# A change to a kernel

A Trainium2 kernel in Tile for eight cores. Each change is traced through the code before it is run; then its result is given, and at the end why.

## The inputs

From the reference program:

~~~python
D_MODEL = 1024
BATCH = 1
SEQ = 1024
DEPTH = 1
EPS = 1e-6
SSM_WIDTH = 512
SSM_GROUP = 16
SSM_GROUPS = SSM_WIDTH // SSM_GROUP
SSM_STATE = 64
DT_MIN = 1e-3
DT_MAX = 1e-1
NSA_HEADS = 8
NSA_KV_HEADS = 2
GQA_RATIO = NSA_HEADS // NSA_KV_HEADS
HEAD_DIM = 64
NSA_WIDTH = NSA_HEADS * HEAD_DIM
KV_WIDTH = NSA_KV_HEADS * HEAD_DIM
CMP_LEN = 32
CMP_STRIDE = 16
CMP_HIDDEN = 256
SLC_LEN = 64
N_SEL = 16
N_LOCAL = 2
WINDOW = 512
Q_BLOCK = 128
BIG = 1e4
REL_BUCKETS = 32
REL_MAX_DIST = 128
D_FF = -(-8 * D_MODEL // (3 * 256)) * 256
IN_SIZES = [SSM_WIDTH, NSA_WIDTH] + [KV_WIDTH] * 6 + [3 * NSA_HEADS, 2 * D_MODEL]
IN_COLS = sum(IN_SIZES)
IN_SPLITS = [int(v) for v in np.cumsum(IN_SIZES)[:-1]]
kernel_name = "hybrid_s5_nsa_gated_block"
~~~

The reference program's inputs, by name, type and shape, before any split over the cores:

~~~text
x: bfloat16 [1, 1024, 1024]
norm_mix_g: bfloat16 [1, 1024]
w_in: bfloat16 [1, 1024, 3864]
ssm_a_re: bfloat16 [1, 32, 64]
ssm_a_im: bfloat16 [1, 32, 64]
ssm_log_dt: bfloat16 [1, 32]
ssm_b_re: bfloat16 [1, 32, 64, 16]
ssm_b_im: bfloat16 [1, 32, 64, 16]
ssm_c_re: bfloat16 [1, 32, 16, 64]
ssm_c_im: bfloat16 [1, 32, 16, 64]
ssm_d: bfloat16 [1, 512]
ssm_w_glu: bfloat16 [1, 512, 512]
w_up_ssm: bfloat16 [1, 512, 1024]
cmp_pos_k: bfloat16 [1, 32, 64]
cmp_pos_v: bfloat16 [1, 32, 64]
cmp_w1_k: bfloat16 [1, 2048, 256]
cmp_w2_k: bfloat16 [1, 256, 64]
cmp_w1_v: bfloat16 [1, 2048, 256]
cmp_w2_v: bfloat16 [1, 256, 64]
rel_bias: bfloat16 [32, 8]
w_up_nsa: bfloat16 [1, 512, 1024]
w_out: bfloat16 [1, 1024, 1024]
norm_ffn_g: bfloat16 [1, 1024]
w_ffn_gate: bfloat16 [1, 1024, 2816]
w_ffn_up: bfloat16 [1, 1024, 2816]
w_ffn_down: bfloat16 [1, 2816, 1024]
norm_final_g: bfloat16 [1024]
~~~

## The kernel

This version passes the check below. Parts that the changes do not touch are left out, as marked.

~~~python
import math
import numpy as np
import ml_dtypes
import concourse.bass as bass
from concourse import mybir, replica_groups
BF = mybir.dt.bfloat16
F32 = mybir.dt.float32
AF = mybir.ActivationFunctionType
OP = mybir.AluOpType
AX = mybir.AxisListType
NEG = -1e30
TWO_PI = 2.0 * math.pi
MAGIC = 12582912.0
EPS = 1e-6
GROUPS = [list(range(8))]
SBUF_BYTES = 207 * 1024
S5_BYTES = 52 * 1024
def input_shard_spec():
    a = ("core_a", "core_b", "hbm")
    return {
        "x": (None, a, None),
        "ssm_a_re": (None, a, None),
        "ssm_a_im": (None, a, None),
        "ssm_log_dt": (None, a),
        "ssm_b_re": (None, a, None, None),
        "ssm_b_im": (None, a, None, None),
        "ssm_c_re": (None, a, None, None),
        "ssm_c_im": (None, a, None, None),
        "ssm_d": (None, a),
        "w_ffn_gate": (None, None, "hbm"),
        "w_ffn_up": (None, None, "hbm"),
        "w_ffn_down": (None, "hbm", None),
        "cmp_w1_k": (None, None, ("core_b", "hbm")),
        "cmp_w1_v": (None, None, ("core_b", "hbm")),
        "rel_bias": (None, a),
    }
def _bucket(d):
    n = np.maximum(d, 0)
    nf = np.maximum(n, 1).astype(np.float32)
    large = 16 + (np.log(nf / np.float32(16)) / np.float32(math.log(128 / 16)) * np.float32(16)).astype(np.int32)
    large = np.minimum(large, 31)
    return np.where(n < 16, n, large)
def _onehot(d):
    oh = np.zeros((33, d.size), np.float32)
    b = _bucket(d)
    ok = d >= 0
    oh[b[ok], np.nonzero(ok)[0]] += 1.0
    oh[31, ok] -= 1.0
    oh[32, ~ok] = 1.0
    return oh
def _bf(a):
    return np.ascontiguousarray(a).astype(ml_dtypes.bfloat16)
def kernel(tc, ins, outs):
    nc = tc.nc
    V, S, P, T, D = nc.vector, nc.scalar, nc.gpsimd, nc.tensor, nc.sync
    ar = np.arange(128)
    c_id = np.eye(128, dtype=np.float32)
    c_j = c_id[::-1]
    c_h4 = np.where(ar[:, None] + ar[None, :] > 127, 0.0, NEG).astype(np.float32)
    b_, c_ = ar // 16, ar % 16
    c_mask = (b_[None, :] + b_[:, None] >= 7).astype(np.float32)
    c_ad = ((b_[None, :] + b_[:, None] == 7) & (c_[None, :] == c_[:, None])).astype(np.float32)
    c_sel = np.zeros((128, 184), np.float32)
    for m in range(16):
        c_sel[m, 7 - m + 56] = 1.0
    c_sel[32, np.arange(184) - 56 > 7] = 1.0
    cst = np.concatenate([c_id, c_j, c_h4, c_mask, c_ad, c_sel], axis=1)
    c_w = np.zeros((128, 4, 240), np.float32)
    for g in range(4):
        for c in range(16):
            c_w[16 * g + c, g, 112 + c] = 1.0
    oh = np.concatenate([_onehot(np.arange(368) - 143), _onehot(255 - np.arange(384))], axis=1)
    d_cst = nc.inline_tensor(_bf(cst), name="c_cst")
    d_w = nc.inline_tensor(_bf(c_w.reshape(128, 960)), name="c_wsel")
    d_oh = nc.inline_tensor(_bf(oh), name="c_onehot")
    f_cst = np.zeros((128, 16 + 128 + 3), np.float32)
    f_cst[:, 0:16] = np.arange(16) - 7.0
    f_cst[:, 16:144] = np.arange(128) + 1.0
    f_cst[:, 144] = np.where(ar >= 64, 0.125, 1.0)
    f_cst[:, 145] = (ar == 0) * 1.0
    f_cst[:, 146] = (ar == 32) * 1.0
    d_f = nc.inline_tensor(f_cst, name="c_f32")
    with (
        tc.sbuf_pool(name="all", bufs=1) as kp,
        tc.tile_pool(name="dram", bufs=1, space=bass.MemoryType.DRAM) as dp,
        tc.psum_pool(name="psb", bufs=2) as pb,
        tc.psum_pool(name="pss", bufs=4) as pss,
    ):
        def big(nm):
            return pb.tile([128, 1024], F32, name=nm, tag="big")
        def sm(nm, dt=F32):
            return pss.tile([128, 512 if dt == F32 else 1024], dt, name=nm, tag="sm")
        plan = {"phase": 0.0, "s5": 0.0}
        arenas = {"main": (0, SBUF_BYTES - S5_BYTES, []), "s5": (SBUF_BYTES - S5_BYTES, SBUF_BYTES, [])}
        def room(shape, dt, arena="main"):
            lo_, hi_, tiles = arenas[arena]
            n = int(np.prod(shape[1:])) * (4 if dt == F32 else 2)
            n = (n + 31) // 32 * 32
            at = lo_
            for lo, hi in sorted((o, o + s_) for o, s_, e_ in tiles if e_ >= plan["s5" if arena == "s5" else "phase"]) + [(hi_, hi_)]:
                if lo - at >= n:
                    return at, n
                at = max(at, hi)
            return None, n
        def sb(shape, dt, nm, end=9, arena="main"):
            off, n = room(shape, dt, arena)
            assert off is not None, (nm, n, plan["phase"])
            arenas[arena][2].append((off, n, end))
            return kp.tile(shape, dt, name=nm, offset=off, tag="at_" + nm, bufs=1)
        def phase(p):
            plan["phase"] = p
        x = sb([128, 1024], BF, "x")
        kk = sb([128, 8, 3, 128], BF, "kk")
        vv = sb([128, 8, 131], BF, "vv")
        qq = sb([128, 8, 128], BF, "qq")
        uq = sb([64, 8, 128], BF, "uq")
        hg = sb([128, 8, 64], BF, "hg")
        z = sb([128, 8, 64], BF, "z")
        oall = sb([128, 8, 64], BF, "oall")
        with tc.collective(replica_groups=GROUPS, shared_outs=[t_[:] for t_ in (kk, vv, qq, uq, hg, z, oall)], sems=7) as cc:
            sems = list(cc.sems)
            def exchange(dst, src, **pattern):
                sem = sems.pop(0)
                inc = cc.remote_dma_broadcast_einops(dst, src, remote_sem=sem, **pattern)
                cc.wait_inc(sem, inc, acquire=[dst])
            def a2a(dst, src, pattern):
                exchange(dst, src, rearrange=pattern)
            order = tc.manual_schedule(engines={mybir.EngineType.PE, mybir.EngineType.DVE, mybir.EngineType.Activation, mybir.EngineType.Pool, mybir.EngineType.SP})
            order.__enter__()
            chain = []
            def bulk(out, in_, depth=2, after=None):
                d_ = D.dma_start(out=out, in_=in_)
                if after is not None:
                    tc.add_manual_dep(d_.ins, after.ins.name, mybir.DependencyInfo(mybir.DependencyClass.Sync, mybir.DependencyReason.DATA), reason="bulk start")
                if len(chain) >= depth:
                    tc.add_manual_dep(d_.ins, chain[-depth].ins.name, mybir.DependencyInfo(mybir.DependencyClass.Sync, mybir.DependencyReason.DATA), reason="bulk chain")
                chain.append(d_)
            idt = sb([128, 128], BF, "idt")
            D.dma_start(out=idt[:], in_=d_cst[:, 0:128])
            ident = idt[:]
            D.dma_start(out=x[:], in_=ins["x"][0])
            cstt = sb([128, 696], BF, "cstt")
            jmat = cstt[:, 0:128]
            h4 = cstt[:, 128:256]
            mask = cstt[:, 256:384]
            adm = cstt[:, 384:512]
            selc = cstt[:, 512:696]
            gmix = sb([128, 8], BF, "gmix")
            D.dma_start(out=gmix[:], in_=ins["norm_mix_g"][0].rearrange("(p k) -> p k", k=8))
            A4 = sb([4, 256], BF, "A4", 3.9)
            for t, nm in enumerate(["ssm_a_re", "ssm_a_im"]):
                D.dma_start(out=A4[:, 128 * t:128 * t + 128].rearrange("p (a n) -> p a n", a=2),
                            in_=bass.AP(ins[nm], 0, [[64, 4], [0, 2], [1, 64]]))
            CC = sb([64, 256], BF, "CC", 3.9)
            P.dma_start(out=CC[:, 64:192].rearrange("p (a n) -> p a n", a=2), in_=bass.AP(ins["ssm_c_im"], 0, [[64, 64], [0, 2], [1, 64]]))
            P.dma_start(out=CC[:].rearrange("p (a n) -> p a n", a=4)[:, 0:4:3], in_=bass.AP(ins["ssm_c_re"], 0, [[64, 64], [0, 2], [1, 64]]))
            ldt = sb([128, 4], BF, "ldt", 3.9)
            D.dma_start(out=ldt[:], in_=bass.AP(ins["ssm_log_dt"], 0, [[0, 128], [1, 4]]))
            fct = sb([128, 147], F32, "fct", 3.9)
            D.dma_start(out=fct[:], in_=d_f[:, :])
            ncst = fct[:, 0:16]
            jrow = fct[:, 16:144]
            wr = ins["w_in"][0].rearrange("(p k) n -> p k n", k=8)
            D.dma_start(out=cstt[:], in_=d_cst[:, 128:824])
            wkv = sb([128, 8, 792], BF, "wkv", 0)
            for k in range(0, 8, 2):
                D.dma_start(out=wkv[:, k:k + 2], in_=wr[:, k:k + 2, 1024:1816])
            Bs = sb([128, 4, 16], BF, "Bs", 3.9)
            Bx = sb([128, 4, 16], BF, "Bx", 3.9)
            bre = ins["ssm_b_re"][0].rearrange("g p c -> p g c")
            bim = ins["ssm_b_im"][0].rearrange("g p c -> p g c")
# ... lines 172 to 189 left out
            dvec = sb([128, 4], BF, "dvec", 3.9)
            mhalf = sb([128, 1], F32, "mhalf")
            V.memset(mhalf[:], -0.5)
            warm = sb([128, 1], F32, "warm")
            S.activation(warm[:], mhalf[:], AF.Exp)
            hpi = sb([128, 1], F32, "hpi", 4, arena="s5")
            V.memset(hpi[:], 0.5 * math.pi)
# ... lines 197 to 210 left out
            P.memset(Gs[:, :, 0:1], 0.0)
            def rstd_of(src, nm, junk):
                ss = sb([128, 1], F32, "ss_" + nm)
                S.activation(junk, src, AF.Square, accum_out=ss[:])
                ms = sb([128, 1], F32, "ms_" + nm)
                V.tensor_scalar(ms[:], ss[:], 1.0 / 1024, EPS, OP.mult, OP.add)
                r = sb([128, 1], F32, "r_" + nm)
                P.tensor_tensor(r[:], ms[:], mhalf[:], OP.pow)
                return r
            wselt = sb([64, 4, 240], BF, "wselt", 4)
# ... lines 221 to 232 left out
            d_gs = nc.inline_tensor(np.concatenate([np.tile(np.array([[1.0, 0.0]], np.float32), (4 * 128, 1)),
                                                    np.tile(np.array([[0.0, 1.0]], np.float32), (4 * 128, 1))]), name="c_gsel")
            pid = D.partition_id()
            D.dma_start(out=gsel[:], in_=d_gs[bass.ds(pid * 128, 128), :])
            wgr = ins["w_ffn_gate"][0].rearrange("(p k) n -> p k n", k=8)
            wur = ins["w_ffn_up"][0].rearrange("(p k) n -> p k n", k=8)
            wdr = ins["w_ffn_down"][0].rearrange("(m p) n -> p m n", p=128)
            wgu, wdt = [], []
            def load_gu(c):
                w_ = 384 if c < 3 else 256
                t_ = sb([128, 2, 8, w_], BF, "wgu%d" % c, 9, arena="s5")
                wgu.append(t_)
                for e, v_ in enumerate((wgr, wur)):
                    bulk(t_[:, e], v_[:, :, 384 * c:384 * c + w_])
            def load_d(c):
                n = 4 if c < 2 else 3
                t_ = sb([128, n, 1024], BF, "wd%d" % c, 9, arena="s5" if c == 0 else "main")
                wdt.append(t_)
                for e in range(0, n, 2):
                    f = min(e + 2, n)
                    bulk(t_[:, e:f], wdr[:, 4 * c + e:4 * c + f])
            def sf(shape, nm, dt=F32):
                return sb(shape, dt, nm, 4, arena="s5")
            s5v = {}
            def s5_setup():
                are, aim = lam[:, 0:4], lam[:, 4:8]
                sh3 = [128, 4, 16]
                def rnd(dst, src, E=V):
                    k_ = sf(list(dst.shape), "rk%d" % rnd.n)
                    rnd.n += 1
                    E.tensor_scalar(k_[:], src, MAGIC, None, OP.add)
                    E.tensor_scalar(k_[:], k_[:], MAGIC, None, OP.subtract)
                    E.tensor_tensor(dst, src, k_[:], OP.subtract)
                rnd.n = 0
                dt_ = sf([128, 4], "dt_")
# ... lines 268 to 273 left out
                th = sf([128, 4], "th")
                S.activation(th[:], xx[:], AF.Tanh, scale=0.5)
                yield
                f8 = sf([128, 4], "f8")
# ... lines 278 to 298 left out
                s1 = sf([128, 8], "s1")
                S.activation(sn[:, 0], ang[:, 0], AF.Sin, scale=TWO_PI)
                S.activation(sn[:, 1], ang[:, 1], AF.Sin, scale=-TWO_PI, bias=hpi[:])
                S.activation(s1[:], yr[:], AF.Sin, scale=TWO_PI)
                den = sf([128, 4], "den")
                t4 = sf([128, 4], "t4")
                V.tensor_tensor(den[:], are, are, OP.mult)
                V.tensor_tensor(t4[:], aim, aim, OP.mult)
                V.tensor_tensor(den[:], den[:], t4[:], OP.add)
                V.reciprocal(den[:], den[:])
                V.tensor_scalar(Bx[0:64].rearrange("p g c -> p (g c)"), Bx[0:64].rearrange("p g c -> p (g c)"), -1.0, None, OP.mult)
                yield
                R_ = sf(sh3, "R_", BF)
                I_ = sf(sh3, "I_", BF)
# ... lines 313 to 316 left out
                tjs = sf([128, 2, 512], "tjs")
                S.activation(tjs[:, 0], angj[:, 0], AF.Sin, scale=TWO_PI)
                S.activation(tjs[:, 1], angj[:, 1], AF.Sin, scale=-TWO_PI, bias=hpi[:])
                sinT, cosT = tjs[:, 0], tjs[:, 1]
                yield
                cpl = {E: [sf([128, 1024 if E is P else 512], "cpl%d%d" % (n, b), BF) for b in range(2)] for n, E in enumerate((V, P))}
                def cplx(nm, i0, n, a_, b_2, op, E):
                    o = sf([128, 4, n, 16], nm, BF)
                    sh = [128, 4, n, 16]
                    u1, u2 = (c_[:, 0:64 * n].rearrange("p (g n c) -> p g n c", g=4, n=n) for c_ in cpl[E])
                    E.tensor_tensor(u1, R_[:, :, i0:i0 + n].unsqueeze(3).to_broadcast(sh), a_[:].unsqueeze(2).to_broadcast(sh), OP.mult)
                    E.tensor_tensor(u2, I_[:, :, i0:i0 + n].unsqueeze(3).to_broadcast(sh), b_2[:].unsqueeze(2).to_broadcast(sh), OP.mult)
                    E.tensor_tensor(o[:], u1, u2, op)
                    return o
# ... lines 331 to 337 left out
                t5 = sf([128, 4], "t5")
                V.scalar_tensor_tensor(em1[:], ex, 1.0, th[:], OP.add, OP.mult)
                V.scalar_tensor_tensor(cm1[:], s1[:, 4:8], -2.0, s1[:, 4:8], OP.mult, OP.mult)
                V.tensor_tensor(ni[:], ex, s1[:, 0:4], OP.mult)
                V.scalar_tensor_tensor(nr[:], cm1[:], 1.0, em1[:], OP.add, OP.mult)
                V.tensor_tensor(t4[:], ni[:], aim, OP.mult)
                V.tensor_tensor(nr[:], nr[:], cm1[:], OP.add)
                V.tensor_tensor(qi[:], ni[:], are, OP.mult)
                V.tensor_tensor(qr[:], nr[:], are, OP.mult)
                V.tensor_tensor(t5[:], nr[:], aim, OP.mult)
                V.tensor_tensor(qr[:], qr[:], t4[:], OP.add)
                V.tensor_tensor(qi[:], qi[:], t5[:], OP.subtract)
                V.tensor_tensor(qr[:], qr[:], den[:], OP.mult)
# ... lines 351 to 359 left out
                V.tensor_tensor(tb[3][:], Bs[:], qib, OP.mult)
                V.tensor_tensor(bs[:], tb[0][:], tb[1][:], OP.add)
                V.tensor_tensor(bx[:], tb[2][:], tb[3][:], OP.subtract)
                yield
                CB = cplx("CB", 8, 8, Cb, Ca, OP.subtract, P)
                yield
                PB = cplx("PB", 7, 8, bs, bx, OP.add, V)
                PBx = cplx("PBx", 7, 8, bx, bs, OP.subtract, P)
                CA = cplx("CA", 0, 16, Ca, Cb, OP.add, P)
# ... lines 369 to 379 left out
                PT = sf([128, 8, 128], "PT", BF)
# ... lines 381 to 392 left out
                MT = sf([128, 4, 128], "MT", BF)
# ... lines 394 to 396 left out
            def s5_run():
# ... lines 398 to 404 left out
                U = sf([128, 4, 128], "U", BF)
# ... lines 406 to 420 left out
                G = sf([128, 512], "G")
                V.tensor_tensor_scan(G[:], rho[:].rearrange("p g j -> p (g j)"), W1[:], 0.0, OP.mult, OP.add)
                Gv = G[:].rearrange("p (g j) -> p g j", g=4)
                P.tensor_tensor(Gc[:, :, 1:129], Gv, cosT.rearrange("p (g j) -> p g j", g=4), OP.mult)
# ... lines 425 to 436 left out
                P.tensor_tensor(y2[:], y32[:], y32[:], OP.mult)
                P.tensor_scalar(y2[:], y2[:], 0.044715, 1.0, OP.mult, OP.add)
                P.tensor_tensor(y2[:], y2[:], y32[:], OP.mult)
                yield
                S.activation(y2[:], y2[:], AF.Tanh, scale=math.sqrt(2.0 / math.pi))
                V.tensor_scalar(y32[:], y32[:], 0.5, None, OP.mult)
                yield
                zsend = sb([128, 8, 64], BF, "zsend", 4, arena="s5")
                for g in range(4):
                    V.scalar_tensor_tensor(zsend[:, :, 16 * g:16 * g + 16], y2[:, 128 * g:128 * g + 128].rearrange("p (t c) -> p t c", t=8), 1.0,
                                           y32[:, 128 * g:128 * g + 128].rearrange("p (t c) -> p t c", t=8), OP.add, OP.mult)
                a2a(z[:], zsend[:], "R (S j) t f -> S (j t) R f")
                plan["s5"] = 4.5
# ... lines 450 to 453 left out
            def step(n, gen=setup):
                for _ in range(n):
                    next(gen, None)
            xn = sb([128, 1024], BF, "xn")
            xv = x[:].rearrange("t (p k) -> t k p", k=8)
            gmb = gmix[:].unsqueeze(2).to_broadcast([128, 8, 128])
# ... lines 460 to 463 left out
            ss1 = sb([128, 1], F32, "ss1")
            S.activation(xn[:], x[:], AF.Square, accum_out=ss1[:])
            prod = sb([128, 8, 128], F32, "prod", 0)
            hhi = sb([128, 8, 128], BF, "hhi", 4)
            hlo = sb([128, 8, 128], BF, "hlo", 0)
            for hh in range(2):
                sl = slice(4 * hh, 4 * hh + 4)
                V.tensor_tensor(prod[:, sl], psv[:, sl], gmb[:, sl], OP.mult)
                S.copy(hhi[:, sl], prod[:, sl])
            for hh in range(2):
                sl = slice(4 * hh, 4 * hh + 4)
                V.tensor_tensor(hlo[:, sl], prod[:, sl], hhi[:, sl], OP.subtract)
            ms1 = sb([128, 1], F32, "ms1")
            V.tensor_scalar(ms1[:], ss1[:], 1.0 / 1024, EPS, OP.mult, OP.add)
            r1 = sb([128, 1], F32, "r1")
            P.tensor_tensor(r1[:], ms1[:], mhalf[:], OP.pow)
            r8 = sb([128, 1], F32, "r8")
            psa = sm("ps_a", BF)
# ... lines 482 to 495 left out
            for k in range(8):
# ... lines 497 to 499 left out
                T.matmul(pkv2[:, 0:128], hlo[:, k], wkv[:, k, 512:640], start=False, stop=(k == 7), skip_group_check=True)
            psr = big("ps_tab")
            T.matmul(psr[0:1, 0:368], tab[:], oht[:, 0:368], start=True, stop=True)
            T.matmul(psr[0:1, 512:896], tab[:], oht[:, 368:752], start=True, stop=True)
            kx = [sb([128, 2, 128], BF, "kx%d" % t, 0) for t in range(3)]
            for t, pp, o_ in ((0, pkv1, 256), (1, pkv2, 0)):
                src = pp[:, o_:o_ + 128].rearrange("p (g c) -> p g c", g=2)
                V.tensor_scalar(kx[t][:, :, 0:64], src, r1[:], None, OP.mult)
                V.scalar_tensor_tensor(kx[t][:, :, 64:128], src, r1[:], kx[t][:, :, 0:64], OP.mult, OP.subtract)
            S.activation(kx[2][:].rearrange("p g (t c) -> p t g c", t=2), pkv1[:, 0:256].rearrange("p (t g c) -> p t g c", t=2, g=2), AF.Copy, scale=r1[:])
            rows = sb([1, 752], BF, "rows", 0)
            S.copy(rows[:, 0:368], psr[0:1, 0:368])
            S.copy(rows[:, 368:752], psr[0:1, 512:896])
            drow = dp.tile([1, 752], BF, name="drow")
# ... lines 514 to 519 left out
            def q_mm(ks):
                for k in ks:
                    for hl in range(2):
                        T.matmul(pq[:], (hhi, hlo)[hl][:, k], wq[:, k], start=(hl == 0 and k == 0), stop=(hl == 1 and k == 7))
            q_mm(range(4))
            ksend = sb([128, 8, 3, 128], BF, "ksend", 0)
            for g in range(2):
# ... lines 527 to 529 left out
                ksv = ksend[:, 4 * g:4 * g + 4].rearrange("p r t f -> p r (t f)")
                e_ = V.tensor_copy if g == 0 else S.copy
                e_(ksv, psk[:, 0:384].unsqueeze(1).to_broadcast([128, 4, 384]))
            a2a(kk[:], ksend[:], "R p S t f -> S p R t f")
            q_mm(range(4, 8))
            vsend = sb([128, 8, 131], BF, "vsend", 0)
            for t, pp, o_ in ((0, pkv1, 384), (1, pkv2, 128)):
                src = pp[:, o_:o_ + 128].rearrange("p (g c) -> p g c", g=2).unsqueeze(2).to_broadcast([128, 2, 4, 64])
                dst = vsend[:, :, 64 * t:64 * t + 64].rearrange("p (g r) c -> p g r c", g=2)
                if t == 0:
                    V.tensor_scalar(dst, src, r1[:], None, OP.mult)
                else:
                    S.activation(dst, src, AF.Copy, scale=r1[:])
            V.tensor_scalar(vsend[:, :, 128:131], pkv2[:, 256:280].rearrange("p (s c) -> p s c", s=8), r1[:], None, OP.mult)
            a2a(vv[:], vsend[:], "R p S f -> S p R f")
# ... lines 545 to 576 left out
            for t in range(4):
                t_ = sb([128, 8, 512], BF, "wbr%d" % t, 4)
                for h in range(2):
                    bulk(t_[:, 4 * h:4 * h + 4], wr[:, 4 * h:4 * h + 4, 1816 + 512 * t:1816 + 512 * t + 512], after=u_last if t == 0 else None)
                wbr.append(t_)
            psp_ = sm("ps_pos", BF)
# ... lines 583 to 589 left out
            gat = sb([128, 8, 3], F32, "gat", 4)
            S.activation(gat[:, :, 2:3], vv[:, :, 128:129], AF.Tanh, scale=0.5)
            S.activation(gat[:, :, 0:2], vv[:, :, 129:131], AF.Tanh, scale=0.5)
            V.tensor_scalar(gat[:], gat[:], 0.5, 0.5, OP.mult, OP.add)
            osend = sb([128, 8, 64], BF, "osend", 4)
            sums = sb([128, 8, 3], F32, "sums", 4)
# ... lines 596 to 631 left out
            def stage1(u, i, t):
                j0 = 0 if t == 0 else max(0, i - 4)
                n = i + 1 - j0
                ps = big("pS")
                scores(ps, i, t, j0)
                V.tensor_reduce(mx[:, i, t:t + 1], ps[:, 0:128 * n], axis=AX.X, op=OP.max, negate=True)
                st[u] = (ps, j0, n)
            def exps(u, i, t):
                ps, j0, n = st[u]
                S.activation(eP[u % 3][:, 0:128 * n], ps[:, 0:128 * n], AF.Exp, bias=mx[:, i, t:t + 1], accum_out=sums[:, i, t:t + 1])
            def flip(u, i, t):
                ps, j0, n = st[u]
                pt = sm("pT", BF)
                for e in range(n):
                    T.transpose(pt[:, 128 * e:128 * e + 128], eP[u % 3][:, 128 * e:128 * e + 128], ident)
                (S.copy if t == 0 else V.tensor_copy)(pTs[u % 3][:, 0:128 * n], pt[:, 0:128 * n])
            def pv(u, i, t):
                ps, j0, n = st.pop(u)
                if t == 0:
                    st[i, "o"] = sm("pO")
                pO = st[i, "o"]
                for e in range(n):
                    T.matmul(pO[:, 64 * t:64 * t + 64], pTs[u % 3][:, 128 * e:128 * e + 128], vv[:, j0 + e, 64 * t:64 * t + 64], start=(e == 0), stop=(e == n - 1))
                if t == 1:
                    S.copy(obuf[:, i, 0:128], pO[:, 0:128])
            def combine(i0):
                sl = sums[:, i0:i0 + 4]
                V.tensor_scalar(sl, sl, 1e-30, None, OP.max)
                V.reciprocal(sl, sl)
                V.tensor_tensor(sl, sl, gat[:, i0:i0 + 4], OP.mult)
                ob = obuf[:, i0:i0 + 4].rearrange("p i (t c) -> p i t c", t=3)
                V.tensor_tensor(ob, ob, sl.unsqueeze(3).to_broadcast([128, 4, 3, 64]), OP.mult)
                V.tensor_tensor(ob[:, :, 0], ob[:, :, 0], ob[:, :, 1], OP.add)
                V.tensor_tensor(osend[:, i0:i0 + 4], ob[:, :, 0], ob[:, :, 2], OP.add)
            def compress():
                psh = sm("ps_hb")
                for l in range(32):
                    T.matmul(psh[:, 0:1], w1bd[:, l], posT[:, l:l + 1], start=(l == 0), stop=(l == 31))
                yield
                hb = sb([128, 1], F32, "hb", 4)
                V.tensor_copy(hb[:], psh[:, 0:1])
                psc = sm("ps_c")
                for l in range(32):
                    T.matmul(psc[:, 64 * (l // 16):64 * (l // 16) + 64], w1bd[:, l], kk[:, :, 2, l % 16:128:16], start=(l % 16 == 0), stop=(l % 16 == 15))
                yield
                hx1 = sb([128, 64], F32, "hx1", 4)
                S.activation(hx1[:], psc[:, 0:64], AF.Identity, bias=hb[:])
                V.tensor_tensor(hx[:, 0:63], psc[:, 65:128], hx1[:, 0:63], OP.add)
                hy = sb([128, 64], F32, "hy", 4)
                V.tensor_tensor(hy[:], hx[:], hx[:], OP.mult)
                V.tensor_scalar(hy[:], hy[:], 0.044715, 1.0, OP.mult, OP.add)
                V.tensor_tensor(hy[:], hy[:], hx[:], OP.mult)
                S.activation(hy[:], hy[:], AF.Tanh, scale=math.sqrt(2.0 / math.pi))
                yield
                V.tensor_scalar(hx[:], hx[:], 0.5, None, OP.mult)
                hs = sb([128, 64], BF, "hs", 4)
                V.scalar_tensor_tensor(hs[:], hy[:], 1.0, hx[:], OP.add, OP.mult)
                exchange(hg[:], hs[:], repeat="R p f -> S p R f")
                yield
                for g in range(2):
                    P.tensor_scalar(w2m[0:64, 4 * g:4 * g + 4, 0:64], w2r[0:64], gsel[0:64, g:g + 1], None, OP.mult)
                    P.tensor_scalar(w2m[0:64, 4 * g:4 * g + 4, 64:128], w2r[0:64], gsel[0:64, g:g + 1], None, OP.mult)
                    P.tensor_scalar(w2m[64:128, 4 * g:4 * g + 4, 128:192], w2r[64:128], gsel[64:128, g:g + 1], None, OP.mult)
                yield
            def cmp_branch():
                yield from compress()
                hgd = sb([128, 8, 2, 64], BF, "hgd", 4)
                V.tensor_copy(hgd[:], hg[:].unsqueeze(2).to_broadcast([128, 8, 2, 64]))
                psk2 = sm("ps_kc")
                for r in range(8):
                    T.matmul(psk2[:, 0:64], w2m[:, r, 0:128], hg[:, r], start=(r == 0), stop=(r == 7))
                for r in range(8):
                    T.matmul(psk2[:, 64:128], hgd[:, r].rearrange("p a n -> p (a n)"), w2m[:, r, 128:192], start=(r == 0), stop=(r == 7))
                kch = sb([128, 64], BF, "kch", 4)
                V.tensor_copy(kch[:, 0:63], psk2[:, 0:63])
                V.tensor_copy(kct[0:64, 0:63], kch[0:64, 0:63])
                V.tensor_tensor(kct[64:128, 0:63], psk2[64:128, 0:63], kch[64:128, 0:63], OP.subtract)
                V.tensor_copy(vct[0:64, 0], psk2[0:64, 64:128])
                V.tensor_copy(vct[64:128, 1], psk2[64:128, 64:128])
                yield
                pc = sm("pC")
                for i in range(8):
                    o = pc[:, 64 * i:64 * i + 64]
                    T.matmul(o, qq[:, i], kct[:], start=True, stop=False)
                    T.matmul(o, qsw[:, i], kct[:], start=False, stop=False)
                    T.matmul(o, fz[:], selc[:, 56 - 8 * i:120 - 8 * i], start=False, stop=True)
                V.tensor_reduce(mx[:, :, 2], pc[:].rearrange("p (i n) -> p i n", i=8), axis=AX.X, op=OP.max, negate=True)
                V.tensor_scalar(mx[:, :, 2], mx[:, :, 2], 1e20, None, OP.min)
                for i in range(8):
                    S.activation(eC[:, i], pc[:, 64 * i:64 * i + 64], AF.Exp, bias=mx[:, i, 2:3], accum_out=sums[:, i, 2:3])
                yield
                ptc = sm("pTc", BF)
                for i in range(4):
                    T.transpose(ptc[:, 128 * i:128 * i + 128], eC[:, 2 * i:2 * i + 2].rearrange("p a n -> p (a n)"), ident)
                V.tensor_copy(pCT[:].rearrange("p a n -> p (a n)"), ptc[:, 0:512])
                yield
                poc = sm("pOc")
                for i in range(8):
                    T.matmul(poc[:, 64 * i:64 * i + 64], pCT[:, i // 2], vct[:, i % 2], start=True, stop=True)
                S.copy(obuf[:, :, 128:192], poc[:].rearrange("p (i c) -> p i c", i=8))
                yield
            def tok_t(src, nm):
                p_ = sm("pt_" + nm, BF)
                o = sb([128, 4, 128], BF, nm, 9)
                for k in range(4):
                    T.transpose(p_[:, 128 * k:128 * k + 128], src[:, 128 * k:128 * k + 128], ident)
                V.tensor_copy(o[:].rearrange("p k t -> p (k t)"), p_[:, 0:512])
                return o
            ztl = {}
            def z_tail():
                zT = tok_t(z[:].rearrange("p r f -> p (r f)"), "zT")
                pgl = sm("pgl")
                for m in range(4):
                    for k in range(4):
                        T.matmul(pgl[:, 128 * m:128 * m + 128], wglu[:, k, 128 * m:128 * m + 128], zT[:, k], start=(k == 0), stop=(k == 3))
                gl = sb([128, 512], BF, "gl", 9)
                S.activation(gl[:], pgl[:], AF.Tanh, scale=0.5)
                yield
                z2 = sb([128, 4, 128], BF, "z2", 9)
                V.scalar_tensor_tensor(z2[:].rearrange("p k t -> p (k t)"), gl[:], 1.0, zT[:].rearrange("p k t -> p (k t)"), OP.add, OP.mult)
                yield
                ta = sb([128, 2, 512], F32, "ta", 9)
                tb_ = sb([128, 2, 512], F32, "tb_", 9)
                tt = sb([128, 2, 512], BF, "tt", 9)
                for n in range(2):
                    pa = sm("pa")
                    for k in range(4):
                        T.matmul(pa[:], z2[:, k], wus[:, k, 512 * n:512 * n + 512], start=(k == 0), stop=(k == 3))
                    V.scalar_tensor_tensor(ta[:, n], gT[:, n], 1.0, pa[:], OP.add, OP.mult)
                    yield
                ztl.update(ta=ta, tb_=tb_, tt=tt)
            def gates():
                for qd in range(4):
                    pg = sm("pg")
                    for h in range(2):
                        for k in range(4 * h, 4 * h + 4):
                            T.matmul(pg[:], hhi[:, k], wbr[qd][:, k], start=(k == 0), stop=(k == 7))
                        if h == 1:
                            S.activation(gT[:, qd], pg[:], AF.Tanh, scale=r05[:])
                        yield
            units = [(i, t) for i in range(7, -1, -1) for t in range(2)]
            gens = {"s": setup, "r": s5_run(), "c": cmp_branch(), "g": gates(), "z": z_tail()}
            plan_it = ['s r c', 's c', 'r c', 'r', 's r', 'c c', 'r', 'r g', 'r g', 'r c', 'c g', 'c g', 'c g z', 'z g', 'z g', 'z g', 'z g', 'z g']
            nu = len(units)
            for u in range(nu + 2):
                if u < nu:
                    stage1(u, *units[u])
                if 0 <= u - 1 < nu:
                    flip(u - 1, *units[u - 1])
                if u < nu:
                    exps(u, *units[u])
                if u >= 2:
                    pv(u - 2, *units[u - 2])
                for g in plan_it[u].replace(" ", ""):
                    next(gens[g], None)
                if u == 14:
                    combine(4)
            combine(0)
            a2a(oall[:], osend[:], "R p S f -> S p R f")
            for g in 'zzz':
                next(gens[g], None)
            phase(4.5)
            load_d(1)
            load_d(2)
            gffn = sb([128, 8], BF, "gffn")
            D.dma_start(out=gffn[:], in_=ins["norm_ffn_g"][0].rearrange("(p k) -> p k", k=8))
            gfin = sb([128, 1024], BF, "gfin", 9)
            D.dma_start(out=gfin[:], in_=bass.AP(ins["norm_final_g"], 0, [[0, 128], [1, 1024]]))
            hTx = sb([128, 8, 128], BF, "hTx")
            part = sb([128, 1024], BF, "part")
            fin = sb([128, 8, 1024], BF, "fin")
            order.__exit__(None, None, None)
        phase(5)
        with tc.collective(replica_groups=GROUPS, shared_outs=[hTx[:], part[:], fin[:]], sems=3) as c2:
            oT = tok_t(oall[:].rearrange("p r f -> p (r f)"), "oT")
            ta, tb_, tt = (ztl[n] for n in ("ta", "tb_", "tt"))
            tT = sb([128, 8, 128], BF, "tT", 9)
            for n in range(2):
                pn = sm("pn")
                for k in range(4):
                    T.matmul(pn[:], oT[:, k], wun[:, k, 512 * n:512 * n + 512], start=(k == 0), stop=(k == 3))
                V.scalar_tensor_tensor(tb_[:, n], gT[:, 2 + n], 1.0, pn[:], OP.add, OP.mult)
                V.scalar_tensor_tensor(tt[:, n], ta[:, n], 0.5, tb_[:, n], OP.mult, OP.add)
                ptt = sm("ptt", BF)
                for k in range(4):
                    T.transpose(ptt[:, 128 * k:128 * k + 128], tt[:, n, 128 * k:128 * k + 128], ident)
                S.copy(tT[:, 4 * n:4 * n + 4].rearrange("p k t -> p (k t)"), ptt[:, 0:512])
            pw = big("pw")
            x1 = sb([128, 1024], F32, "x1", 9)
            for n in range(2):
                for k in range(8):
                    T.matmul(pw[:, 512 * n:512 * n + 512], tT[:, k], wout[:, k, 512 * n:512 * n + 512], start=(k == 0), stop=(k == 7))
                V.scalar_tensor_tensor(x1[:, 512 * n:512 * n + 512], pw[:, 512 * n:512 * n + 512], 0.5, x[:, 512 * n:512 * n + 512], OP.mult, OP.add)
            r2 = rstd_of(x1[:], "ffn", xn[:])
            h2 = sb([128, 1024], BF, "h2", 9)
            V.tensor_scalar(h2[:], x1[:], r2[:], None, OP.mult)
            h2v = h2[:].rearrange("t (p k) -> t k p", k=8)
            hT2 = sb([128, 8, 128], BF, "hT2", 9)
            ps2 = sm("ps_h2", BF)
            ps2v = ps2[:].rearrange("p (k t) -> p k t", k=8)
            for k in range(8):
                T.transpose(ps2v[:, k], h2v[:, k], ident)
            for hh in range(2):
                V.tensor_tensor(hT2[:, 4 * hh:4 * hh + 4], ps2v[:, 4 * hh:4 * hh + 4],
                                gffn[:, 4 * hh:4 * hh + 4].unsqueeze(2).to_broadcast([128, 4, 128]), OP.mult)
            def to_peer(dst, src, sem):
                for arm in tc.SwitchCoreId([mybir.EngineType.Pool], n=128):
                    to = replica_groups.get_hbm_peer(arm.pa)
                    c2.remote_dma(dst, src, remote_sem=c2.sems[sem], pid=to.peer_pid, routing_id=to.peer_routing_id, dma_engine_mask=to.peer_dma_mask)
                c2.wait_inc(c2.sems[sem], 16, acquire=[dst])
            to_peer(hTx[:], hT2[:], 0)
            act = [sb([128, 11, 128], BF, "act%d" % b, 9) for b in range(2)]
            def gate_up(src, dst):
                for m0 in range(0, 11, 2):
                    nb = min(2, 11 - m0)
                    pf = sm("pf")
                    for e in range(2):
                        for b in range(nb):
                            m = m0 + b
                            for k in range(8):
                                T.matmul(pf[:, 256 * e + 128 * b:256 * e + 128 * b + 128], wgu[m // 3][:, e, k, 128 * (m % 3):128 * (m % 3) + 128], src[:, k],
                                         start=(k == 0), stop=(k == 7))
                    w_ = 128 * nb
                    tg = tgs[(m0 // 2) % 2]
                    t2 = t2s[(m0 // 2) % 2]
                    S.activation(tg[:, 0:w_], pf[:, 0:w_], AF.Tanh, scale=0.5)
                    V.scalar_tensor_tensor(t2[:, 0:w_], tg[:, 0:w_], 1.0, pf[:, 0:w_], OP.add, OP.mult)
                    V.tensor_tensor(dst[:, m0:m0 + nb].rearrange("p m t -> p (m t)"), t2[:, 0:w_], pf[:, 256:256 + w_], OP.mult)
            def down(a_):
                pd = big("pd")
                for m in range(11):
                    for n in range(2):
                        T.matmul(pd[:, 512 * n:512 * n + 512], a_[:, m], wdt[m // 4][:, m % 4, 512 * n:512 * n + 512], start=(m == 0), stop=(m == 10))
                return pd
            tgs = [sb([128, 256], F32, "tg%d" % b) for b in range(2)]
            t2s = [sb([128, 256], F32, "t2_%d" % b) for b in range(2)]
            gate_up(hT2, act[0])
            gate_up(hTx, act[1])
            pdx = down(act[1])
            psend = sb([128, 1024], BF, "psend")
            S.activation(psend[:], pdx[:], AF.Copy, scale=0.5)
            to_peer(part[:], psend[:], 1)
            pd = down(act[0])
            V.tensor_tensor(x1[:], x1[:], part[:], OP.add)
            x2 = sb([128, 1024], F32, "x2", 9)
            V.scalar_tensor_tensor(x2[:], pd[:], 0.5, x1[:], OP.mult, OP.add)
            r3 = rstd_of(x2[:], "fin", xn[:])
            yo = sb([128, 1024], BF, "yo", 9)
            V.scalar_tensor_tensor(yo[:], x2[:], r3[:], gfin[:], OP.mult, OP.mult)
            inc = c2.remote_dma_broadcast_einops(fin[:], yo[:], remote_sem=c2.sems[2], repeat="R p f -> S p R f")
            c2.wait_inc(c2.sems[2], inc, acquire=[fin[:]])
        D.dma_start(out=outs[0][0].rearrange("(r p) f -> p r f", p=128), in_=fin[:])
~~~

## The check

Each version is built for the chip and then run in the instruction-level simulator with its race detector on. The run must end, and the outputs must be finite and agree with the reference within bounds. A version can fail by a data race, a semaphore race, a deadlock, NaN or inf, wrong values, a read of memory that it has not written, or a refusal by the build. The simulator fills memory that was never written with NaN and refuses most reads of bytes that still belong to an earlier tile. Tile gives a tile its slot at its first write; tiles of one tag take their slots in the order in which the code first writes them, while other ready work may be reordered; a deadlock over slots is found when the kernel is built. The race detector takes semaphore waits and drains, with what follows from them, as order. Queue order serves between TensorE's matmuls and transposes, except in the row-tile case below; on another engine it does not order a compute instruction's write after an earlier compute instruction's read, whatever the distance. It also counts as data races, when nothing orders them, two engines on one PSUM bank and 32-partition quadrant, reads included; two matmuls from different row tiles of one tiling mode into one bank and quadrant; and two Pool instructions in which different Q7 cores both read or both write the same 16 partitions, the cores being counted from each operand's start partition. A wait on an engine's compute instruction covers its earlier compute instructions. Most reads of SBUF or PSUM bytes last written under another tensor's name are refused, padding included.

## Change 1, to the kernel above

~~~diff
--- before.py
+++ after.py
@@ -3,6 +3,7 @@
 import ml_dtypes
 import concourse.bass as bass
 from concourse import mybir, replica_groups
+from concourse.replica_groups import PhysicalAddress
 BF = mybir.dt.bfloat16
 F32 = mybir.dt.float32
 AF = mybir.ActivationFunctionType
@@ -799,7 +800,7 @@
             D.dma_start(out=gfin[:], in_=bass.AP(ins["norm_final_g"], 0, [[0, 128], [1, 1024]]))
             hTx = sb([128, 8, 128], BF, "hTx")
             part = sb([128, 1024], BF, "part")
-            fin = sb([128, 8, 1024], BF, "fin")
+            fin = sb([128, 7, 1024], BF, "fin")
             order.__exit__(None, None, None)
         phase(5)
         with tc.collective(replica_groups=GROUPS, shared_outs=[hTx[:], part[:], fin[:]], sems=3) as c2:
@@ -858,10 +859,10 @@
                     V.scalar_tensor_tensor(t2[:, 0:w_], tg[:, 0:w_], 1.0, pf[:, 0:w_], OP.add, OP.mult)
                     V.tensor_tensor(dst[:, m0:m0 + nb].rearrange("p m t -> p (m t)"), t2[:, 0:w_], pf[:, 256:256 + w_], OP.mult)
             def down(a_):
-                pd = big("pd")
-                for m in range(11):
-                    for n in range(2):
-                        T.matmul(pd[:, 512 * n:512 * n + 512], a_[:, m], wdt[m // 4][:, m % 4, 512 * n:512 * n + 512], start=(m == 0), stop=(m == 10))
+                pd = [sm("pd%d" % n) for n in range(2)]
+                for n in range(2):
+                    for m in range(11):
+                        T.matmul(pd[n][:], a_[:, m], wdt[m // 4][:, m % 4, 512 * n:512 * n + 512], start=(m == 0), stop=(m == 10))
                 return pd
             tgs = [sb([128, 256], F32, "tg%d" % b) for b in range(2)]
             t2s = [sb([128, 256], F32, "t2_%d" % b) for b in range(2)]
@@ -869,15 +870,40 @@
             gate_up(hTx, act[1])
             pdx = down(act[1])
             psend = sb([128, 1024], BF, "psend")
-            S.activation(psend[:], pdx[:], AF.Copy, scale=0.5)
+            S.activation(psend[:, 0:512], pdx[0][:], AF.Copy, scale=0.5)
+            V.tensor_scalar(psend[:, 512:1024], pdx[1][:], 0.5, None, OP.mult)
             to_peer(part[:], psend[:], 1)
             pd = down(act[0])
-            V.tensor_tensor(x1[:], x1[:], part[:], OP.add)
             x2 = sb([128, 1024], F32, "x2", 9)
-            V.scalar_tensor_tensor(x2[:], pd[:], 0.5, x1[:], OP.mult, OP.add)
-            r3 = rstd_of(x2[:], "fin", xn[:])
+            ss3 = sb([128, 2], F32, "ss3")
+            xg = sb([128, 1024], F32, "xg", 9)
+            for n in range(2):
+                h_ = slice(512 * n, 512 * n + 512)
+                V.tensor_tensor(x1[:, h_], x1[:, h_], part[:, h_], OP.add)
+            for n in range(2):
+                h_ = slice(512 * n, 512 * n + 512)
+                V.scalar_tensor_tensor(x2[:, h_], pd[n][:], 0.5, x1[:, h_], OP.mult, OP.add)
+                S.activation(xn[:, h_], x2[:, h_], AF.Square, accum_out=ss3[:, n:n + 1])
+            ms3 = sb([128, 1], F32, "ms3")
+            V.tensor_scalar(ms3[:], ss3[:, 0:1], ss3[:, 1:2], None, OP.add)
+            V.tensor_scalar(ms3[:], ms3[:], 1.0 / 1024, EPS, OP.mult, OP.add)
+            r3 = sb([128, 1], F32, "r3")
+            P.tensor_tensor(r3[:], ms3[:], mhalf[:], OP.pow)
+            V.tensor_tensor(xg[:], x2[:], gfin[:], OP.mult)
             yo = sb([128, 1024], BF, "yo", 9)
-            V.scalar_tensor_tensor(yo[:], x2[:], r3[:], gfin[:], OP.mult, OP.mult)
-            inc = c2.remote_dma_broadcast_einops(fin[:], yo[:], remote_sem=c2.sems[2], repeat="R p f -> S p R f")
-            c2.wait_inc(c2.sems[2], inc, acquire=[fin[:]])
-        D.dma_start(out=outs[0][0].rearrange("(r p) f -> p r f", p=128), in_=fin[:])
+            V.tensor_scalar(yo[:, 0:640], xg[:, 0:640], r3[:], None, OP.mult)
+            S.activation(yo[:, 640:1024], xg[:, 640:1024], AF.Copy, scale=r3[:])
+            for arm in tc.SwitchCoreId([mybir.EngineType.Pool], n=256):
+                rank = arm.logical % 8
+                if rank == 0:
+                    total = 0
+                    for r in range(1, 8):
+                        src = replica_groups.logical_to_physical_core_id(arm.logical + r, arm.node_id_4)
+                        total += bin(replica_groups.get_dma_mask_from_physical(src, arm.pa.phys)).count("1")
+                    c2.wait_inc(c2.sems[2], total, acquire=[fin[:]])
+                else:
+                    to = PhysicalAddress.from_phys(replica_groups.logical_to_physical_core_id(arm.logical - rank, arm.node_id_4))
+                    c2.remote_dma(fin[:, rank - 1], yo[:], remote_sem=c2.sems[2], pid=to.pnc, routing_id=to.rid,
+                                  dma_engine_mask=replica_groups.get_dma_mask_from_physical(arm.pa.phys, to.phys))
+        D.dma_start(out=outs[0][0, 0:128], in_=yo[:])
+        D.dma_start(out=outs[0][0, 128:1024].rearrange("(r p) f -> p r f", p=128), in_=fin[:])
~~~

### Trace

1. Hunks in order.
- Import of `PhysicalAddress`.
- `fin` shrinks from [128, 8, 1024] to [128, 7, 1024] bf16, 16384 to 14336 bytes per partition.
- `down` returns two `sm` tiles (one bank each) instead of one `big`; the loop order becomes n outer, m inner.
- `psend` is filled in halves by Activation and Vector.
- The residual and square sum are split in halves; new tiles are `ss3`, `xg`, `ms3`, `r3`.
- `yo` is written in columns 0:640 by Vector and 640:1024 by Activation.
- The broadcast becomes a gather: ranks 1 to 7 send to rank 0's `fin`; only rank 0 waits on `c2.sems[2]`.
- The output store is split into `yo` and `fin`.

2. PSUM slots. `sm("pd%d" % n)` allocates [128, 512] F32, which is 2048 bytes or one bank, tag "sm" with 4 slots. `gate_up` uses six `pf` tiles per call, for m0 = 0, 2, 4, 6, 8, 10, twelve in all. `pdx` then takes two slots and the second `down` takes the other two. Each `pf` has its last reader in the `V.tensor_tensor` that follows it, so slots free without any later allocation being needed. `pdx` readers are the two `psend` writes, which depend on `pdx` alone. No slot cycle forms.

3. Accumulation groups. For n = 0, m runs 0..10 into `pd[0]`, with `start=(m == 0)` and `stop=(m == 10)`; then n = 1 uses another bank. The Trainium skill's PSUM page says a first matmul clears bits over its bank and quadrants only, so separate banks keep the groups independent. The last operand, m = 10, reads `wdt[2][:, 2]`, inside the n = 3 extent of `load_d(2)`.

4. Does the split `psend` collide in PSUM? Activation reads `pdx[0]` and Vector reads `pdx[1]`, which are two live tiles and hence two banks. They write disjoint column ranges of `psend`, and `to_peer(part[:], psend[:], 1)` reads the entire tile, so it depends on both writers. Closed.

5. The residual. For n = 0, x1[:, 0:512] gains part[:, 0:512]; for n = 1, columns 512:1024. `part` was acquired in `to_peer`. Then x2 halves read `pd[n]` and `x1`, with only one PSUM input per Vector instruction. `xn` halves receive the Square output; its earlier use was the junk output of `rstd_of` for "ffn", on the same Activation engine, and Tile tracks the accesses after `order.__exit__`.

6. The statistic. `ss3[:, 0:1]` and `ss3[:, 1:2]` are both written by `accum_out` before `ms3` reads them: one as input, the other as a [P, 1] fp32 scalar. The sum divided by 1024 plus EPS, raised to -0.5 on Pool, equals what `rstd_of` computed. All operands are in SBUF from partition 0. `xg` is x2 times gfin in fp32; `yo` is `xg` times `r3`. The value differs from the old expression only by rounding order. The two writers of `yo` cover 640 + 384 = 1024 columns.

7. The gather's indices. Rank 1 writes `fin[:, 0]`, rank 4 writes `fin[:, 3]`, rank 7 writes `fin[:, 6]`; seven slots, in bounds. On rank 0, `yo` goes to output rows 0:128, and `fin` to rows 128:1024, which is 7 x 128 = 896 rows. Rank 0's result is placed properly.

8. The semaphore. Only rank 0 receives increments on `c2.sems[2]`, and its wait is for the sum of the mask bit counts over r = 1..7. Each sender uses `get_dma_mask_from_physical(arm.pa.phys, to.phys)`, while the receiver counts `get_dma_mask_from_physical(src, arm.pa.phys)`: the same argument pair, so the count agrees provided one increment comes per engine in the mask. `to_peer` waits 16 with a peer mask, which is consistent with that if the mask has 16 bits; the Trainium skill does not say. A partial wait cannot pass early, because all seven senders are required for the total.

9. Now ranks 1 to 7. Their arm contains only `c2.remote_dma(fin[:, rank - 1], yo[:], ...)`, whose destination is on rank 0. Does anything write their own `fin`? Before the change, the einops broadcast with `repeat="R p f -> S p R f"` delivered to every core, and each core waited. After it, the only senders address `arm.logical - rank`, the group's rank 0. No memset of `fin` is printed, and `fin` is otherwise named only in its allocation, in `shared_outs` and in the two final lines.

10. Does any guard keep ranks 1 to 7 from reading it? The line `D.dma_start(out=outs[0][0, 128:1024].rearrange("(r p) f -> p r f", p=128), in_=fin[:])` stands outside the `SwitchCoreId` loop, so every core executes it. On rank 5, for example, all 14336 bytes per partition are read with no write under the name `fin` on that core.

11. What lies in those bytes? `fin` is placed by `room` at phase 4.5, which treats every tile with end below 4.5 as free: `wkv` (12672 bytes, end 0), `prod`, `hhi`, the four `wbr` tiles (8192 bytes each, end 4), and others. A first-fit 14336-byte hole is therefore likely to lie over such tiles. The exact offset depends on lines left out. Either the bytes belong to an earlier tile, which the simulator refuses, or they were never written and hold NaN.

12. Would `shared_outs` count as the write? It declares `fin` as a remote destination; it puts no data on a core to which nothing is sent. Output rows 128:1024 of ranks 1 to 7 are also wrong by content, and rows 0:128 there hold the rank's own block instead of rank 0's. Whether the check compares those cores' outputs is not printed; the read itself occurs regardless.

13. Weighing. The arithmetic, PSUM use and rank 0's gather hold up. The unguarded store of `fin` on seven cores is certain on every schedule, and reads bytes no one wrote under that name. The expected first failure is a refused read on a rank other than 0. A pass would require those reads to go unchecked and only rank 0's output to count.

Verdict before the run: it reads memory that it has not written, or goes out of bounds (chance of passing: 30 in 100).

### Result

The version read memory that it had not written, or went out of bounds.

~~~text
concourse.bass_interp.WorkerFailure: Worker process crashed during simulation: 2 (exit code 1), 3 (exit code 1), 4 (exit code 1), 7 (exit code 1), 8 (exit code 1)
Worker 2 raised RuntimeError: Attempt to read data for sbuf tensor fin_1237 (id: 168) accessed memory that's potentially conflicting with
- qsend_400 (line 110, id: 85)
- ux_458 (line 110, id: 105)
- qsw_469 (line 110, 
~~~

## Trying a fix

Steps 10 and 11 found it: worker 2 refuses `fin_1237` (id 168), still holding bytes of `qsend_400`, `ux_458` and `qsw_469`, where the message is cut. Workers 2, 3, 4, 7 and 8 are named. One local write before the collective gives every core defined bytes.

~~~diff
--- before.py
+++ after.py
@@ -802,4 +802,5 @@
             part = sb([128, 1024], BF, "part")
             fin = sb([128, 7, 1024], BF, "fin")
+            V.memset(fin[:], 0.0)
             order.__exit__(None, None, None)
         phase(5)
~~~

The memset writes all 7 slots under the name `fin` after the last uses of the tiles below it, so ranks 1 to 7 store zeros and rank 0 stores what it gathered. Space is unchanged. The memset stands before the second collective, whose entry should order it before the senders' writes. The main risk is a comparison of outputs on ranks other than 0, which the gather leaves incomplete; a miscounted mask total could also show now. Chance of passing: 66 in 100.

The patched version passed the check.

The run confirms the read of `fin` was the fault: with a local write before it the check passes, not run on a chip. The memset only makes the read defined. Ranks 1 to 7 still run both stores and hold no full result: zeros in rows 128:1024, their own block in rows 0:128. Both stores could be confined to rank 0, which no run tested. The whole gather is kept; each core gains one Vector write, overwritten on rank 0.

## Why change 1 failed

The deciding rule, that most reads of SBUF or PSUM bytes last written under another tensor's name are refused, comes from the check's text. Before the change the broadcast with `repeat="R p f -> S p R f"` wrote all eight slots of `fin` on every core, and that protected the store outside the arms.

On a chip the unrepaired read would fetch stale bytes into the same rows of those seven cores, which are not the result in either version; rank 0 is unaffected. By the code, only the checker objects. Not run on a chip.

The trace in hindsight. Steps 9 to 11 decided it. The result shows step 11's first case: bytes there belonged to earlier tiles. Which offset was chosen rests on left-out lines, as step 11 said. Step 9's list of the places that name `fin` is slightly off: of the two final lines only the last names it, and `acquire=[fin[:]]` is missing from the list; neither of these writes `fin`.

Step 8, "A partial wait cannot pass early", treats `wait_inc` as a wait that rank 0 executes; it only declares a count and holds no engine. The store of `fin` stands after the arms, so on every core it waits for the largest count that an arm declares, and the join pads the arms that declare none; "only rank 0 waits" in step 1 missed this. Step 8's conclusion holds for that store on rank 0, and the outcome is untouched, since a padded count writes no data. The mask's bit count there was left open; the patched version keeps that sum and passed, which bears it out in the simulator.

Step 12 noted wrong rows on ranks 1 to 7. The patched version has that too, with zeros in rows 128:1024, so the check accepts it. Step 13 called for rank 0's output alone to count as one condition of a pass, and the run fits that.

To carry over. When a broadcast becomes a gather to one core, check every read of the receive buffer that all cores still execute: on a core that is no destination, nothing has written it under its name unless a local instruction does, and such a write makes the read defined without making the data the result.
